# A change to a kernel

A Trainium2 kernel in Tile. Each change is traced through the code before it is run; then its result is given, and at the end why.

## The inputs

From the reference program:

~~~python
D_MODEL = 1024
BATCH = 1
SEQ = 512
DEPTH = 2
FOX_HEADS = 8
FOX_HEAD_DIM = 64
DIFF_HEADS = 4
DIFF_HEAD_DIM = 64
DIFF_V_DIM = 2 * DIFF_HEAD_DIM
FOX_WIDTH = FOX_HEADS * FOX_HEAD_DIM
DIFF_WIDTH = DIFF_HEADS * DIFF_V_DIM
MIX_WIDTH = FOX_WIDTH + DIFF_WIDTH
D_FF = 2816
Q_BLOCK = 128
ROPE_THETA = 10000.0
NORM_EPS = 1e-5
FFN_RES_WEIGHT = 0.5
IN_SPLITS = [FOX_WIDTH, FOX_WIDTH, FOX_WIDTH, FOX_HEADS,
             2 * DIFF_HEADS * DIFF_HEAD_DIM, 2 * DIFF_HEADS * DIFF_HEAD_DIM, DIFF_WIDTH]
IN_COLS = int(sum(IN_SPLITS))
IN_OFFSETS = [int(v) for v in np.cumsum(IN_SPLITS)[:-1]]
CHUNK = 64
RMS_EPS = 1e-6
M_HEADS = 4
M_HEAD_DIM = D_MODEL // 4
M_WIDTH = M_HEADS * M_HEAD_DIM
CONV_K = 4
P_GROUPS = 4
P_WINDOWS = (2, 4, 8, 16)
P_GROUP_DIM = D_MODEL // 4
P_WIDTH = P_GROUPS * P_GROUP_DIM
A_IN = 3 * M_WIDTH + 2 * M_HEADS + 2 * P_WIDTH
A_OUT_IN = M_WIDTH + P_WIDTH
C_HEADS = 8
QK_NOPE = 128
QK_ROPE = 64
QK_HEAD = QK_NOPE + QK_ROPE
V_HEAD = 128
def setup_inputs(seed=0):
    out = dict(first_inputs(seed))
    for name, value in second_inputs(seed + 1).items():
        if name != "x":
            out[name + "_2"] = value
    return out
def setup_inputs(seed=0):
    import zlib
    import numpy as np
    out = dict(_drawn_inputs(seed))
    spreads = {}
    factors = {'ffn1_norm': 3.072,
     'lambda_q2': 3.473,
     'diff_subln': 2.718,
     'ffn2_norm': 4.394,
     'a_norm_g_2': 2.756,
     'a_conv_b_2': 2.892,
     'a_head_norm_g_2': 7.653,
     'a_skip_2': 8.0,
     'c_norm_g_2': 8.0,
     'c_q_norm_g_2': 8.0,
     'c_kv_norm_g_2': 8.0,
     'c_qn_g_2': 8.0,
     'c_kn_g_2': 8.0}
    for name, (base, spread) in spreads.items():
        noise = np.random.default_rng([zlib.crc32(name.encode()), seed]).standard_normal(out[name].shape)
        drawn = base * np.exp(spread * noise) if base else spread * noise
        out[name] = __import__('jax').numpy.asarray(drawn.astype(out[name].dtype))
    for name, factor in factors.items():
        out[name] = (out[name] * factor).astype(out[name].dtype)
    return out
~~~

## The kernel

This version passes the check below. Parts that the changes do not touch are left out, as marked.

~~~python
import math
from contextlib import ExitStack
import numpy as np
import concourse.bass as bass
import concourse.tile as tile
from concourse import bass_utils, mybir
from concourse._compat import with_exitstack
F32 = mybir.dt.float32
F32R = mybir.dt.float32r
I32 = mybir.dt.int32
AF = mybir.ActivationFunctionType
ALU = mybir.AluOpType
ENG = mybir.EngineType
S = 512
D = 1024
KD = D // 128
DFF = 2816
KF = DFF // 128
KH = KF // 2
NB = S // 128
BIG = 1.0e30
TRI = [0, 512, 896, 1152]
TRI_N = 1280
WINDOWS = (2, 4, 8, 16)
TWO_PI = 2.0 * math.pi
class VecTable:
    def __init__(self):
        self.cols = {}
        self.items = []
        self.n = 0
    def add(self, name, n):
        self.cols[name] = self.n
        self.items.append(name)
        self.n += n
VT = VecTable()
# ... lines 36 to 52 left out
CONSTS = {}
_at = 0
for _n, _w in (
    ("ident", 128), ("maskT", 128), ("late", 128), ("chunk", 128), ("sel8", 8), ("sel16", 16), ("sel2", 4), ("rcnt", 4 * 16), ("cols", 8),
    ("tri", S), ("cos", S), ("sin", S), ("reset", S),
):
    CONSTS[_n] = (_at, _w)
    _at += _w
NCONST = _at
NSMALL = CONSTS["tri"][0]
def const_table():
    f = np.float32
    t = np.zeros((128, NCONST), f)
    def put(name, a, rows=128):
        o, w = CONSTS[name]
        t[:rows, o : o + w] = a
# ... lines 69 to 71 left out
    put("late", late)
    put("tri", np.concatenate([np.zeros((128, S - 128)), late], 1))
    put("chunk", np.where(p[None, :] // 64 > p[:, None] // 64, -BIG, 0.0))
    put("maskT", np.where(p[:, None] > p[None, :], -BIG, 0.0))
# ... lines 76 to 85 left out
    put("sel2", np.tile([1.0, 0.0, 0.0, 1.0], (128, 1)))
# ... lines 87 to 100 left out
PLAN = """
# ... lines 102 to 117 left out
PLAN_C = """
# ... lines 119 to 129 left out
class Weights:
    CH = 1024
    HF = 1024
    def __init__(self, nc, dram, raw_pool, pool):
        self.nc, self.dram, self.raw_pool, self.pool = nc, dram, raw_pool, pool
        self.blocks = []
        self.made = []
        self.at = 0
        self.loaded = 0
        self.halves = 0
        self.raw = {}
        self.hl = {}
        self.total = dram.shape[0] * self.CH
    def load_first(self):
        for c in range(2):
            t = self.raw_pool.tile([128, self.CH], F32, name=f"wr{c}", tag="wraw")
            self.raw[c] = t
            self.loaded += 1
            for s in self.pieces(c):
                self.nc.sync.dma_start(t[:, s], self.dram[c][:, s])
                yield
    def pieces(self, h):
        n = self.HF // 4 if h < 2 else self.HF
        return [slice(i, i + n) for i in range(0, self.HF, n)]
    def load_to(self, n):
        while self.loaded < min(n, self.dram.shape[0]):
            c = self.loaded
            t = self.raw_pool.tile([128, self.CH], F32, name=f"wr{c}", tag="wraw")
            self.nc.sync.dma_start(t, self.dram[c])
            self.raw[c] = t
            self.loaded += 1
    def split_to(self, n):
        per = self.CH // self.HF
        while self.halves < min(n, self.dram.shape[0] * per):
# ... lines 164 to 166 left out
            hi = self.pool.tile([128, self.HF], F32R, name=f"wh{h}", tag="whi")
            lo = self.pool.tile([128, self.HF], F32R, name=f"wl{h}", tag="wlo")
# ... lines 169 to 186 left out
        def get(k):
            o = start + k * width
            h, c = divmod(o, self.HF)
            assert c + width <= self.HF, (key, segs, c)
            hi, lo = self.hl[h]
            return hi[:, c : c + width], lo[:, c : c + width]
        return get
    def ahead(self):
        self.split_to(self.split_ahead)
@with_exitstack
def model(ctx: ExitStack, tc: tile.TileContext, a, out, weights_out, stop=None):
    nc = tc.nc
    V, A, G, PE = nc.vector, nc.scalar, nc.gpsimd, nc.tensor
    ctx.enter_context(tc.manual_schedule(engines={ENG.PE, ENG.SP}))
    cpool = ctx.enter_context(tc.tile_pool(name="cpool", bufs=1))
    gp = ctx.enter_context(tc.tile_pool(name="gp", bufs=1))
    wide = ctx.enter_context(tc.tile_pool(name="wide", bufs=1))
    rawp = ctx.enter_context(tc.tile_pool(name="rawp", bufs=3))
    wp = ctx.enter_context(tc.tile_pool(name="wp", bufs=3))
    ps_pool = ctx.enter_context(tc.tile_pool(name="psp", bufs=8, space=bass.MemoryType.PSUM))
    counter = [0]
    def nm(s):
        counter[0] += 1
        return f"{s}_{counter[0]}"
    NG = 61
    def T(s="t", w=S):
        return gp.tile([128, w], F32, name=nm(s), tag="g", bufs=NG)
    def R(s="r", w=S):
        return gp.tile([128, w], F32R, name=nm(s), tag="g", bufs=NG)
    def L(s, dt=F32):
        return gp.tile([128, TRI_N], dt, name=nm(s), tag="long", bufs=4)
    def C(s, w=8):
        return gp.tile([128, w], F32, name=nm(s), tag="col", bufs=40)
    def PS(s="ps"):
        return ps_pool.tile([128, S], F32, name=nm(s), tag="ps")
    def f(t):
        return t.bitcast(F32)
    vec = cpool.tile([128, VT.n], F32, name="vec")
    cst = cpool.tile([128, NSMALL], F32, name="cst")
    x = [cpool.tile([128, S], F32, name=f"x{k}") for k in range(KD)]
# ... lines 227 to 235 left out
    def const(name, rows=128):
        o, w = CONSTS[name]
        return cst[:rows, o : o + w]
    def col(name, k=0, rows=128):
        o = VT.cols[name] + k
        return vec[:rows, o : o + 1]
    def table(name):
        t = T(name)
        o, w = CONSTS[name]
        nc.sync.dma_start(t, a["consts"][:, o : o + w])
        return t
    ident = const("ident")
    ones = cpool.tile([128, 128], F32R, name="ones")
# ... lines 249 to 254 left out
    def act(out, in_, func, **kw):
        name = tables.get(func)
        if name is not None and name != loaded["set"]:
            by = A.preload_act_table_set(name).ins
            for i in loaded["users"]:
                order(by, i)
            loaded.update(set=name, by=by, users=[])
        ins = A.activation(out, in_, func, **kw).ins
        if name is not None:
            order(ins, loaded["by"])
            loaded["users"].append(ins)
        return ins
    def order(later, earlier):
        tc.add_manual_dep(later, earlier.name, mybir.DependencyInfo(mybir.DependencyClass.NoSync, mybir.DependencyReason.DATA), reason="table")
    start = []
    def mm3(ps, w, m, start, stop):
        PE.matmul(ps, w[0], m[0], start=start, stop=False)
        PE.matmul(ps, w[0], m[1], start=False, stop=False)
        PE.matmul(ps, w[1], m[0], start=False, stop=stop)
    def split(src, s="s", hi=None, lo=None, eng=V, heng=A):
        hi = R(s + "h") if hi is None else hi
        lo = R(s + "l") if lo is None else lo
        if heng is G:
            G.tensor_scalar(hi, src, 1.0, 1.0, ALU.mult, ALU.mult)
        else:
            act(hi, src, AF.Copy)
        eng.tensor_tensor(lo, src, f(hi), op=ALU.subtract)
        return hi, lo
    def colsums(ps, *srcs):
        for t in range(NB):
            for i, o in enumerate(srcs):
                PE.matmul(ps[:, t : t + 1], o[:, t * 128 : (t + 1) * 128], one_at(o), start=i == 0, stop=i == len(srcs) - 1)
        return ps[:, :NB]
    def one_at(o):
        b = o.base_partition()
        return f(ones[b : b + o.shape[0], 0:1])
    def rsqrt_cols(v):
        n = v.shape[-1]
        r, t = C("r", n), C("t", n)
        act(t, v, AF.Ln, scale=-2.0)
        act(r, t, AF.Exp, scale=-0.5)
        V.tensor_tensor(t, r, r, op=ALU.mult)
        V.tensor_tensor(t, t, v, op=ALU.mult)
        V.scalar_tensor_tensor(r, t, 1.5, r, op0=ALU.add, op1=ALU.mult)
        return r
    def half_mean(ps, n, eps):
        v = C("v", NB)
        V.tensor_scalar(v, ps, -0.5 / n, -0.5 * eps, ALU.mult, ALU.add)
        return v
    def spread(c):
        ps = PS("sp")
        for t in range(NB):
            PE.transpose(ps[:, t * 128 : (t + 1) * 128], c[:, t : t + 1].to_broadcast([128, 128]), ident)
        return ps
    class Norm:
        def __init__(self, gain, n, eps):
            self.gain, self.n, self.eps = gain, n, eps
            self.hl = []
            self.acc = None
        def add(self, src, k, square=True):
            hi, lo = R("nh"), R("nl")
            one = act(hi, src, AF.Copy, scale=self.gain(k))
            two = V.scalar_tensor_tensor(lo, src, self.gain(k), f(hi), op0=ALU.mult, op1=ALU.subtract).ins
            self.hl.append((hi, lo))
            if square:
                self.square(src, k)
            return one, two
        def square(self, src, k):
            sq = T("sq")
            act(sq, src, AF.Square)
            if self.acc is None:
                self.acc = sq
            else:
                eng = V if k == KD - 1 else G
                eng.tensor_tensor(self.acc, self.acc, sq, op=ALU.add)
        def squares(self):
            sq = [T("sq") for _ in range(KD)]
            for k in range(KD):
                act(sq[k], x[k], AF.Square)
                if k > 1:
                    (V if k % 2 else G).tensor_tensor(sq[k % 2], sq[k % 2], sq[k], op=ALU.add)
            V.tensor_tensor(sq[0], sq[0], sq[1], op=ALU.add)
            self.acc = sq[0]
        def sums(self):
            self.v = half_mean(colsums(PS("cs"), self.acc), self.n, self.eps)
            self.cols = rsqrt_cols(self.v)
        def finish(self):
            self.rstd = T("rstd")
            act(self.rstd, spread(self.cols), AF.Copy)
            return self.rstd
        def rc(self, t):
            return self.cols[:, t : t + 1]
    def mtile(blk, hl, ps=None, ks=None, first=True, last=True, nk=None):
        ps = PS("mt") if ps is None else ps
        ks = list(range(len(hl))) if ks is None else ks
        for i, k in enumerate(ks):
            mm3(ps, blk(k), hl[k], start=first and i == 0, stop=last and i == len(ks) - 1)
        return ps
    def pair_first(b0, b1, hl):
        p0, p1 = PS("pf"), PS("pf")
        n = len(hl)
        mtile(b0, hl, p0, range(n - 1), last=False)
        mtile(b1, hl, p1, range(n - 1), last=False)
        mtile(b0, hl, p0, [n - 1], first=False)
        mtile(b1, hl, p1, [n - 1], first=False)
        return p0, p1
    def pair_of_one(b, hl):
        ps = PS("pf"), PS("pf")
        for k, m in enumerate(hl):
            w = b(k)
            for i, p in enumerate(ps):
                mm3(p, [t[:, i * 128 : (i + 1) * 128] for t in w], m, start=k == 0, stop=k == len(hl) - 1)
        return ps
    def ffn(nrm, kgu, kdn, l, nxt):
        rst = [None]
        def weights(j):
            return ws.take((kgu, l), 0, KD, [(j * 128, 128)]), ws.take((kgu, l), 0, KD, [(DFF + j * 128, 128)])
        def hidden(pg, pu):
            z, u = T("z"), T("u")
            V.tensor_tensor(z, pg, rst[0], op=ALU.mult)
            act(z, z, AF.Silu)
            V.tensor_tensor(u, pu, rst[0], op=ALU.mult)
            V.tensor_tensor(u, z, u, op=ALU.mult)
            return split(u, "hid")
        def first_two():
            p0 = pair_of_one(ws.take((kgu, l), 0, KD, [(0, 128), (DFF, 128)]), nrm.hl)
            if nrm.acc is None:
                nrm.squares()
            b1 = weights(1)
            pg = mtile(b1[0], nrm.hl)
            nrm.sums()
            pu = mtile(b1[1], nrm.hl)
            rst[0] = nrm.finish()
            h = [hidden(*p0), hidden(pg, pu)]
            ws.ahead()
            return h
        def gate_up(j):
            b = weights(j)
            r = hidden(mtile(b[0], nrm.hl), mtile(b[1], nrm.hl))
            ws.ahead()
            return r
        def down(m, half, hid):
            b = ws.take((kdn, l), half * KH * 128, KH, [(m * 128, 128)])
            ps = mtile(b, hid)
            V.scalar_tensor_tensor(x[m], ps, 0.5, x[m], op0=ALU.mult, op1=ALU.add)
            if half == 1:
                nxt.add(x[m], m)
            ws.ahead()
# ... lines 403 to 412 left out
    def vecgain(name):
        return lambda k: col(name, k)
    def finish_early():
        for k in range(KD):
            nc.sync.dma_start(out[:, k, :], x[k])
# ... lines 418 to 430 left out
    def rotate(ps, cos, sin):
        t1, t2 = T("t1"), T("t2")
        for j in range(4):
            act(t2[32 * j : 32 * j + 32], ps[32 * (j ^ 1) : 32 * (j ^ 1) + 32], AF.Copy)
        V.tensor_tensor(t1, ps, cos, op=ALU.mult)
        G.tensor_tensor(t2, t2, sin, op=ALU.mult)
        V.tensor_tensor(t1, t1, t2, op=ALU.add)
        return t1
    NAT = [0, 128, 384, 768]
    GROUPS = [[0], [1], [2, 3]]
    class Attention:
        def __init__(self, comps, scale, v, dv, bias=None, mask=None, mask_r=None, lam=None):
            self.comps, self.scale, self.v, self.dv = comps, scale, v, dv
            self.bias, self.mask, self.mask_r, self.lam = bias, mask, mask_r, lam
            self.kscale = None
            self.P = []
            self.rs = []
        def scores(self, c):
            qk = self.comps[c]
            banks = {3: (PS("sc"), 0)}
            banks[2] = (PS("sc"), 0)
            p = PS("sc")
            banks[1], banks[0] = (p, 128), (p, 0)
            P = L("P")
            self.P.append(P)
            m, rs = C("m"), C("rs")
            self.rs.append(rs)
            for qb in range(NB):
                ps, o = banks[qb]
                n = (qb + 1) * 128
                for i, (q, k) in enumerate(qk):
                    PE.matmul(ps[:, o : o + n], q[:, qb * 128 : n], k[:, :n], start=i == 0, stop=i == len(qk) - 1 and self.mask_r is None)
                if self.mask_r is not None:
                    PE.matmul(ps[:, o + n - 128 : o + n], ident_r, self.mask_r, start=False, stop=True)
            for qb in range(NB):
                ps, o = banks[qb]
                n = (qb + 1) * 128
                s = ps[:, o : o + n]
                dst = P[:, NAT[qb] : NAT[qb] + n]
                mc, rc = m[:, qb : qb + 1], rs[:, qb : qb + 1]
                if self.kscale is None:
                    bias = self.bias[:, :n] if self.bias is not None else self.mask[:, S - n :]
                    V.tensor_tensor_reduce(dst, s, bias, -self.scale, 3.0e38, ALU.add, ALU.min, mc)
                    act(dst, dst, AF.Exp, bias=mc, scale=-1.0, accum_out=rc)
                else:
                    V.tensor_tensor_reduce(dst, s, self.kscale[:, :n], self.qscale(qb), -3.0e38, ALU.mult, ALU.max, mc)
                    V.tensor_scalar(mc, mc, -1.0, None, ALU.mult)
                    act(dst, dst, AF.Exp, bias=mc, accum_out=rc)
                V.reciprocal(rc, rc)
                if len(self.comps) == 1:
                    G.tensor_scalar(dst, dst, rc, 1.0, ALU.mult, ALU.mult)
                elif c == 1:
                    p0 = self.P[0][:, NAT[qb] : NAT[qb] + n]
                    G.tensor_scalar(dst, dst, rc, self.lam, ALU.mult, ALU.mult)
                    V.scalar_tensor_tensor(p0, p0, self.rs[0][:, qb : qb + 1], dst, op0=ALU.mult, op1=ALU.subtract)
        def transposes(self):
            P = self.P[0]
            self.PT = L("PTh", F32R), L("PTl", F32R)
            for grp in GROUPS:
                ps = PS("tr")
                o = 0
                for kb in grp:
                    for qb in range(kb, NB):
                        PE.transpose(ps[:, o : o + 128], P[:, NAT[qb] + kb * 128 : NAT[qb] + kb * 128 + 128], ident)
                        o += 128
                sl = slice(TRI[grp[0]], TRI[grp[0]] + o)
                split(ps[:, :o], hi=self.PT[0][:, sl], lo=self.PT[1][:, sl])
        def step(self, s):
            {"S": lambda: self.scores(0), "s": lambda: self.scores(1), "T": self.transposes, "P": self.pv, "Q": self.done2, "N": self.done3}[s]()
        def done2(self):
            pass
        def done3(self):
            pass
        def pv(self):
            ps = PS("pv")
            for kb in range(NB):
                sl = slice(TRI[kb], TRI[kb] + S - kb * 128)
                mm3(ps[: self.dv, kb * 128 :], self.v(kb), [t[:, sl] for t in self.PT], kb == 0, kb == NB - 1)
            self.o = ps
            self.done(ps)
    def thirds(q, k):
        return [(q[0], k[0]), (q[0], k[1]), (q[1], k[0])]
    def run_heads(heads, fills):
        prev = late = None
        for h, head in enumerate(heads):
            for c in range(len(head.comps)):
                head.scores(c)
                if c == 0:
                    if late is not None:
                        late.done2()
                    if prev is not None:
                        prev.transposes()
                for fn in fills[h][c]:
                    fn()
            if late is not None:
                late.done3()
            if prev is not None:
                prev.pv()
            for fn in fills[h][-1]:
                fn()
            late, prev = prev, head
        return late, prev
    lam_t = T("lam")
    nc.sync.dma_start(lam_t, a["lam"].rearrange("p a b -> p (a b)"))
    lam_s = cpool.tile([128, 4], F32, name="lam_s")
    lam_c = [cpool.tile([128, 1], F32, name=f"lam{l}") for l in range(2)]
    def lambdas():
        scr = T("lams")
        for i in range(4):
            V.tensor_tensor_reduce(scr[:, :64], lam_t[:, 128 * i : 128 * i + 64], lam_t[:, 128 * i + 64 : 128 * i + 128], 1.0, 0.0, ALU.mult, ALU.add, lam_s[:, i : i + 1])
        act(lam_s, lam_s, AF.Exp)
        for l in range(2):
            init = 0.8 - 0.6 * math.exp(-0.3 * l)
            V.scalar_tensor_tensor(lam_c[l], lam_s[:, 2 * l : 2 * l + 1], init, lam_s[:, 2 * l + 1 : 2 * l + 2], op0=ALU.add, op1=ALU.subtract)
    sel8 = cpool.tile([128, 8], F32R, name="sel8")
    ident_r = cpool.tile([128, 128], F32R, name="ident_r")
    sel16 = cpool.tile([128, 16], F32R, name="sel16")
    sel2 = cpool.tile([128, 4], F32R, name="sel2")
    chunk_r = cpool.tile([128, 128], F32R, name="chunk_r")
    late_r = cpool.tile([128, 128], F32R, name="late_r")
    def small_constants():
        for t, src in ((sel8, const("sel8")), (ident_r, ident), (sel16, const("sel16")), (sel2, const("sel2")), (chunk_r, const("chunk")), (late_r, const("late"))):
            one = act(t, src, AF.Copy)
            if start:
                order(one, start[0])
    def stacked_weights(src, n, at, name):
        w = T(name, KD * n).rearrange("p (k n) -> p k n", n=n)
        nc.sync.dma_start(w, src)
        m = at + n
        s = wide.tile([128, KD * m], F32R, name=nm(name), tag="stacked")
        G.memset(f(s), 0.0)
        s = s.rearrange("p (k n) -> p k n", n=m)
        split(w, hi=s[:, :, :n], lo=s[:, :, at:])
        return s
    def stacked(ps, w, n, at, hl, ks):
        for k in ks:
            hi, lo = hl[k]
            both = lambda: PE.matmul(ps[: at + n], w[:, k, :], hi, start=k == 0, stop=k == KD - 1)
            if k == 0:
                both()
            PE.matmul(ps[:n], w[:, k, :n], lo, start=False, stop=False)
            if k > 0:
                both()
    def residual(x_m, ps):
        V.tensor_tensor(x_m, ps, x_m, op=ALU.add)
    def mixer(nrm, l, nxt):
        key = ("w_in", l)
        lam_init = 0.8 - 0.6 * math.exp(-0.3 * l)
        fq, fk, dq, dk = [None] * 4, [None] * 4, [None] * 4, [None] * 4
        fv, dv = {}, {}
        o = [None] * KD
        st = {}
        gw = stacked_weights(a["ffw"][l], 8, 32, "ffw")
        st["tri"], cos, sin = table("tri"), table("cos"), table("sin")
        def blk(c0):
            return ws.take(key, 0, KD, [(c0, 128)])
        def halves(r):
            return slice(64 * r, 64 * r + 64), slice(64 - 64 * r, 128 - 64 * r)
        def operands(dst, i, z):
            if dst is fq or dst is dq:
                dst[i] = R("q"), R("q")
                for r in range(2):
                    own, other = halves(r)
                    split(z[own], hi=dst[i][r][own], lo=dst[i][r][other], eng=G, heng=A)
            else:
                dst[i] = R("k"), R("k"), R("kl")
                for r in range(2):
                    own, other = halves(r)
                    split(z[own], hi=dst[i][r][own], lo=dst[i][2][own], eng=G, heng=A)
                for r in range(2):
                    own, other = halves(r)
                    act(dst[i][r][other], z[own], AF.Copy)
        def pair(q, k, r):
            own, _ = halves(r)
            return [(q[r], k[r]), (q[r][own], k[2][own])]
        def plain(dst, i, ps):
            z = T("z")
            V.tensor_tensor(z, ps, st["rst"], op=ALU.mult)
            operands(dst, i, z)
        def rope(dst, i, ps):
            t = rotate(ps, st["cos"], st["sin"])
            return lambda: operands(dst, i, t)
        def project(dst, i, c0, evict):
            hold = {}
            def part(j):
                def go():
                    if j == 0:
                        hold["b"], hold["p"] = blk(c0), PS("mt")
                    mtile(hold["b"], nrm.hl, hold["p"], ks=(2 * j, 2 * j + 1), first=j == 0, last=j == 3)
                    if j == 3:
                        hold["later"] = evict(dst, i, hold["p"])
                        ws.ahead()
                return go
            return [part(j) for j in range(4)] + [lambda: hold["later"] and hold["later"]()]
        def stack(dst, t, i, ps):
            dst[t, i] = R("vs")
            s = dst[t, i].rearrange("p (h c d) -> p h c d", c=2, d=64)
            src = ps.rearrange("p (h d) -> p h d", d=64)
            act(s[:, :, 0], src, AF.Copy, scale=st["rc"](t))
            V.scalar_tensor_tensor(s[:, :, 1], src, st["rc"](t), f(s[:, :, 0]), op0=ALU.mult, op1=ALU.subtract)
        def apart(dst, t, i, ps):
            dst[t, i] = R("vs")
            hi, lo = dst[t, i][:, :256], dst[t, i][:, 256:]
            act(hi, ps, AF.Copy, scale=st["rc"](t))
            V.scalar_tensor_tensor(lo, ps, st["rc"](t), f(hi), op0=ALU.mult, op1=ALU.subtract)
        def values(dst, i, c0, evict):
            hold = {}
            def part(t):
                def go():
                    if t == 0:
                        hold["b"] = ws.take(key, 0, KD, [(c0 + 256 * i, 256)])
                    ps = PS("v")[:, :256]
                    for k in range(KD):
                        mm3(ps, [y[:, t * 128 : (t + 1) * 128] for y in nrm.hl[k]], hold["b"](k), k == 0, k == KD - 1)
                    evict(dst, t, i, ps)
                    if t % 2:
                        ws.ahead()
                return go
            return [part(t) for t in range(NB)]
        def gates(ps):
            t = T("ff")[:8]
            act(t, ps[32:40], AF.Copy)
            V.tensor_tensor(t, ps[:8], t, op=ALU.add)
            V.tensor_tensor(t, t, st["rst"][:8], op=ALU.mult)
            V.tensor_scalar(t, t, col(("forget_bias", l), 0, 8), None, ALU.add)
            log_sigmoid(t, 8)
            cum = T("cum")[:8]
            V.tensor_tensor_scan(cum, t, t, 0.0, ALU.add, ALU.bypass)
            cr = R("cr")
            G.memset(f(cr)[:40], 0.0)
            split(cum, hi=cr[0:8], lo=cr[32:40])
            st["cr"] = cr
        def fox_bias(h):
            ps = PS("cb")
            PE.matmul(ps, sel8[:40, h : h + 1].to_broadcast([40, 128]), st["cr"][:40], start=True, stop=True)
            nb = T("nb")
            act(nb, ps, AF.Copy)
            return nb
        class Fox(Attention):
            def __init__(self, h):
                self.h = h
                super().__init__([None], 0.125, None, 64, mask_r=late_r)
            def scores(self, c):
                i, r = divmod(self.h, 2)
                self.comps = [pair(fq[i], fk[i], r)]
                self.bias = fox_bias(self.h)
                super().scores(c)
            def pv(self):
                ps = PS("pv")
                n, c = divmod(self.h, 4)
                for kb in range(NB):
                    sl = slice(TRI[kb], TRI[kb] + S - kb * 128)
                    v, d = fv[kb, n][:, 128 * c : 128 * c + 128], ps[:, kb * 128 :]
                    both = lambda: PE.matmul(d, v, self.PT[0][:, sl], start=kb == 0, stop=kb == NB - 1)
                    if kb == 0:
                        both()
                    PE.matmul(d[:64], v[:, :64], self.PT[1][:, sl], start=False, stop=False)
                    if kb > 0:
                        both()
                i, r = divmod(self.h, 2)
                rows = slice(64 * r, 64 * r + 64)
                if r == 0:
                    o[i] = R("oh"), R("ol")
                t = T("fo")
                act(t[rows], ps[64:], AF.Copy)
                V.tensor_tensor(t[rows], ps[:64], t[rows], op=ALU.add)
                split(t[rows], hi=o[i][0][rows], lo=o[i][1][rows], eng=G)
        class Diff(Attention):
            def __init__(self, h):
                self.h = h
                super().__init__([None, None], 0.125, None, 128, mask=st["tri"], lam=lam_c[l])
            def scores(self, c):
                self.comps[c] = pair(dq[self.h], dk[self.h], c)
                n, r = divmod(self.h, 2)
                self.v = lambda kb: [dv[kb, n][:, at : at + 128] for at in (128 * r, 256 + 128 * r)]
                super().scores(c)
            def done(self, ps):
                self.y = T("dy")
                act(self.y, ps, AF.Copy)
                self.sq = T("dsq")
                act(self.sq, ps, AF.Square)
            def done2(self):
                self.r = rsqrt_cols(half_mean(colsums(PS("cs"), self.sq), 128, 1e-5))
            def done3(self):
                V.scalar_tensor_tensor(self.y, self.y, st["subln"], spread(self.r), op0=ALU.mult, op1=ALU.mult)
                o[4 + self.h] = split(self.y, "od")
        p0, p1 = pair_first(blk(0), blk(512), nrm.hl)
        pg = PS("ff")
        stacked(pg, gw, 8, 32, nrm.hl, range(4))
        nrm.sums()
        stacked(pg, gw, 8, 32, nrm.hl, range(4, KD))
        st["rst"] = nrm.finish()
        st["rc"] = nrm.rc
        gates(pg)
        plain(fq, 0, p0)
        plain(fk, 0, p1)
        if l == 0:
            lambdas()
        st["subln"] = C("subln", 1)
        V.tensor_scalar(st["subln"], col(("diff_subln", l)), 1.0 - lam_init, None, ALU.mult)
        st["cos"], st["sin"] = T("cosr"), T("sinr")
        V.tensor_tensor(st["cos"], cos, st["rst"], op=ALU.mult)
        V.tensor_tensor(st["sin"], sin, st["rst"], op=ALU.mult)
        def wout_a(m):
            def go():
                b = ws.take(("w_out", l), 0, 4, [(m * 128, 128)])
                residual(x[m], mtile(b, o[:4], ks=range(4)))
                ws.ahead()
            return go
        work, heads = {}, {}
        for i in range(2):
            work[f"fv{i}"] = values(fv, i, 1024, stack)
            work[f"dv{i}"] = values(dv, i, 2568, apart)
        for i in range(4):
            work[f"fq{i}"] = project(fq, i, 128 * i, plain)
            work[f"fk{i}"] = project(fk, i, 512 + 128 * i, plain)
            work[f"dq{i}"] = project(dq, i, 1544 + 128 * i, rope)
            work[f"dk{i}"] = project(dk, i, 2056 + 128 * i, rope)
            heads[f"D{i}"] = Diff(i)
        for h in range(8):
            heads[f"F{h}"] = Fox(h)
        for m in range(KD):
            work[f"w{m}"] = [wout_a(m)]
        for token in PLAN.split():
            name, _, i = token.partition(".")
            if name in heads:
                heads[name].step(i)
            else:
                work[name][int(i or 0)]()
        last = heads["D3"]
        blks = {}
        def part_b(m, ks, ps=None):
            if m not in blks:
                blks[m] = ws.take(("w_out", l), 512, 4, [(m * 128, 128)])
            b = blks[m]
            return mtile(lambda k: b(k - 4), o, ps, ks=ks, first=4 in ks, last=7 in ks)
        pss = [part_b(0, [4, 5, 6])]
        last.done2()
        pss += [part_b(m, [4, 5, 6]) for m in (1, 2)]
        last.done3()
        pss += [part_b(m, [4, 5, 6]) for m in (3, 4)]
        for m in range(KD):
            if m < 5:
                part_b(m, [7], pss[m])
            else:
                pss.append(part_b(m, [4, 5, 6, 7]))
            residual(x[m], pss[m])
            nxt.add(x[m], m)
            ws.ahead()
    class ChainedNorm(Norm):
        def __init__(self, g1, g2):
            super().__init__(g2, D, 1e-6)
            self.g1 = g1
            self.acc1 = None
        def add(self, src, k):
            sq = T("sq")
            act(sq, src, AF.Square)
            if self.acc1 is None:
                self.acc1 = sq
            else:
                G.tensor_tensor(self.acc1, self.acc1, sq, op=ALU.add)
            V.tensor_scalar(src, src, self.g1(k), None, ALU.mult)
            super().add(src, k)
        def sums(self):
            self.cols1 = rsqrt_cols(half_mean(colsums(PS("cs"), self.acc1), D, 1e-5))
            t = C("t", NB)
            V.tensor_tensor(t, self.cols1, self.cols1, op=ALU.mult)
            V.tensor_tensor(t, colsums(PS("cs"), self.acc), t, op=ALU.mult)
            self.cols = rsqrt_cols(half_mean(t, D, 1e-6))
            V.tensor_tensor(self.cols, self.cols, self.cols1, op=ALU.mult)
        def finish(self):
            r1 = T("rstd1")
            act(r1, spread(self.cols1), AF.Copy)
            for k in range(KD):
                G.tensor_tensor(x[k], x[k], r1, op=ALU.mult)
            return super().finish()
    def angles():
        cols = const("cols")
        pi = gp.tile([128, S], I32, name=nm("pos"), tag="g", bufs=NG)
        nc.sync.dma_start(pi, a["pos"][0].partition_broadcast(128))
        ang, k, kh = T("ang"), T("kk"), T("kh")
        V.tensor_copy(ang, pi)
        V.tensor_scalar(ang, ang, cols[:, 0:1], None, ALU.mult)
        magic = 12582912.0
        V.tensor_scalar(k, ang, 1.0 / TWO_PI, cols[:, 1:2], ALU.mult, ALU.add)
        V.tensor_scalar(k, k, magic, None, ALU.add)
        V.tensor_scalar(k, k, magic, None, ALU.subtract)
        V.tensor_scalar(kh, k, 1.0 / 4096.0, magic, ALU.mult, ALU.add)
        V.tensor_scalar(kh, kh, magic, 4096.0, ALU.subtract, ALU.mult)
        V.tensor_tensor(k, k, kh, op=ALU.subtract)
        c1 = math.floor(TWO_PI * 512) / 512
        c2 = math.floor((TWO_PI - c1) * 2.0**21) / 2.0**21
        c3 = TWO_PI - c1 - c2
        for c in (c1, c2, c3):
            for t in (kh, k):
                V.scalar_tensor_tensor(ang, t, -c, ang, op0=ALU.mult, op1=ALU.add)
        V.tensor_scalar(ang, ang, cols[:, 2:3], None, ALU.add)
        lim = float(np.nextafter(np.float32(math.pi), np.float32(0)))
        V.tensor_scalar(ang, ang, lim, -lim, ALU.min, ALU.max)
        act(ang, ang, AF.Sin)
        cos, sin = T("cosp"), T("sinp")
        for j in range(4):
            d, sn, cs = slice(32 * j, 32 * j + 32), slice(64 * (j // 2), 64 * (j // 2) + 32), slice(64 * (j // 2) + 32, 64 * (j // 2) + 64)
            act(cos[d], ang[cs], AF.Copy)
            act(sin[d], ang[sn], AF.Copy, scale=1.0 if j % 2 else -1.0)
        return cos, sin
    def layer_a(nrm, nxt):
        key = ("a_w_in_2", 0)
        st = {}
        yb, ya = [None] * KD, [None] * KD
        reset = table("reset")
        maskT_r = R("maskTr", 128)
        act(maskT_r, const("maskT"), AF.Copy)
        gw = stacked_weights(a["agw"], 48, 64, "agw")
        def blk(c0):
            return ws.take(key, 0, KD, [(c0, 128)])
        def scaled(ps, s):
            z = T(s)
            V.tensor_tensor(z, ps, st["rst"], op=ALU.mult)
            return z
        def pool_mix(i, ps):
            g = i // 2
            w = WINDOWS[g]
            xs = scaled(ps, "xp")
            s = xs
            for sh in (1, 2, 4, 8)[: g + 1]:
                t = T("pw")
                G.tensor_tensor(t[:, sh:], s[:, sh:], s[:, : S - sh], op=ALU.add)
                G.tensor_copy(t[:, :sh], s[:, :sh])
                s = t
            G.tensor_tensor(s[:, : w - 1], s[:, : w - 1], const("rcnt")[:, g * 16 : g * 16 + w - 1], op=ALU.mult)
            G.tensor_scalar(s, s, 1.0 / w, 1.0, ALU.mult, ALU.mult)
            G.tensor_tensor(s, s, xs, op=ALU.subtract)
            return split(s, "mix", eng=G, heng=G)
        def pool_out(g, mix, zs):
            for m in range(2):
                b = ws.take(("a_pool_w_2", (0, g)), 0, 2, [(m * 128, 128)])
                ps = mtile(b, mix[2 * g : 2 * g + 2])
                i = 2 * g + m
                V.scalar_tensor_tensor(zs[i], ps, col("a_pool_scale_2", i), zs[i], op0=ALU.mult, op1=ALU.mult)
                yb[i] = split(zs[i], "yb")
        def silu(ps, fn=AF.Silu):
            z = scaled(ps, "zs")
            act(z, z, fn)
            return z
        mix, zs = [None] * KD, [None] * KD
# ... lines 877 to 882 left out
        p5 = mtile(blk(3080 + 5 * 128), nrm.hl)
        st["rst"] = nrm.finish()
        for i, p in ((6, p6), (7, p7), (4, p4), (5, p5)):
            mix[i] = pool_mix(i, p)
# ... lines 887 to 896 left out
        V.tensor_tensor(ig, ps[32:48], ig, op=ALU.add)
        V.tensor_tensor(lf, lf, st["rst"][:16], op=ALU.mult)
        V.tensor_scalar(lf, lf, col("b_f", 0, 16), None, ALU.add)
        V.tensor_tensor(ig, ig, st["rst"][:16], op=ALU.mult)
        V.tensor_scalar(ig, ig, col("b_i", 0, 16), None, ALU.add)
        log_sigmoid(lf, 16)
# ... lines 903 to 923 left out
        def head_x(h):
# ... lines 925 to 927 left out
            for i in (2 * h, 2 * h + 1):
                z = scaled(mtile(blk(i * 128), nrm.hl), "xm")
                hd.xm.append(split(z, "xm"))
                y = T("xc")
                act(y, z, AF.Identity, bias=col("a_conv_b_2", i), scale=col(("a_conv_w_2", 3), i))
                for j in range(1, 4):
                    V.scalar_tensor_tensor(y[:, j:], z[:, : S - j], col(("a_conv_w_2", 3 - j), i), y[:, j:], op0=ALU.mult, op1=ALU.add)
# ... lines 935 to 954 left out
        def head_scores(hd):
            h = hd.h
            W = L("W")
            hd.P = L("Ph", F32R), L("Pl", F32R)
            for sb in range(NB):
                n = S - sb * 128
                pb = PS("xb")
                r = h * 4 + sb
                PE.matmul(pb[:, :n], sel16[:48, r : r + 1].to_broadcast([48, 128]), xr[:48, sb * 128 :], start=True, stop=False)
                PE.matmul(pb[:, :128], ident_r, maskT_r, start=False, stop=True)
                w = W[:, TRI[sb] : TRI[sb] + n]
                act(w, pb[:, :n], AF.Exp, bias=bcol[:, 16 * sb + r : 16 * sb + r + 1])
                ps = PS("sT")
                for k in range(2):
# ... lines 969 to 972 left out
        def head_num(hd):
            num = [PS("num") for _ in range(2)]
            den, pe = PS("den"), PS("em")
            PE.matmul(pe, sel16[:48, 4 * hd.h : 4 * hd.h + 1].to_broadcast([48, 128]), em[:48], start=True, stop=True)
            emb = T("emb")
            act(emb, pe, AF.Copy)
# ... lines 979 to 1003 left out
        def head_om(hd):
            hd.om = []
            for i in (2 * hd.h, 2 * hd.h + 1):
                hd.om.append(silu(mtile(blk(1024 + i * 128), nrm.hl), AF.Sigmoid))
                ws.ahead()
        def head_zm(hd):
            hd.zm = []
            for i in (2 * hd.h, 2 * hd.h + 1):
                hd.zm.append(silu(mtile(blk(2056 + i * 128), nrm.hl)))
                ws.ahead()
        def head_norm(hd):
            hd.r = rsqrt_cols(half_mean(colsums(PS("cs"), hd.sq), 256, 1e-6))
        def head_out(hd):
            r = spread(hd.r)
            for m in range(2):
                i = 2 * hd.h + m
                y = hd.y[m]
                V.scalar_tensor_tensor(y, y, col("a_head_norm_g_2", i), r, op0=ALU.mult, op1=ALU.mult)
                V.scalar_tensor_tensor(y, hd.xc[m], col("a_skip_2", i), y, op0=ALU.mult, op1=ALU.add)
                G.tensor_tensor(y, y, hd.zm[m], op=ALU.mult)
                ya[i] = split(y, "ya")
        def wout(m, r0, ops):
            b = ws.take(("a_w_out_2", 0), r0 * 128, len(ops), [(m * 128, 128)])
            residual(x[m], mtile(b, ops))
            ws.ahead()
# ... lines 1029 to 1066 left out
    def layer_c(nrm, cos, sin):
        key = ("c_w_in_2", 0)
        H = 8
        q, k, qr, qsq, ksq_, rows_, rqk, kb_, z, o = ([None] * H for _ in range(10))
        rsq, v = [None] * 4, [None] * 4
        def blk(segs, nk=KD, name=key, r0=0):
            return ws.take(name, r0, nk, segs)
        def cblk(c0):
            return blk([(c0, 128)])
        def zproj(h):
            hold = {}
            def first():
                hold["b"], hold["p"] = cblk(704 + 128 * h), PS("z")
                mtile(hold["b"], nrm.hl, hold["p"], ks=range(4), last=False)
            def second():
                mtile(hold["b"], nrm.hl, hold["p"], ks=range(4, KD), first=False)
                z[h] = T("z")
                V.tensor_tensor(z[h], hold["p"], nrm.rstd, op=ALU.mult)
                act(z[h], z[h], AF.Silu)
                ws.ahead()
            return [first, second]
# ... lines 1088 to 1100 left out
        SQ = 192.0**0.5
# ... lines 1102 to 1156 left out
        def gained(ps, g, s):
            hi, lo = R(s + "h"), R(s + "l")
            act(hi, ps, AF.Copy, scale=g)
            V.scalar_tensor_tensor(lo, ps, g, f(hi), op0=ALU.mult, op1=ALU.subtract)
            sq = T("sq")
            act(sq, ps, AF.Square)
            return hi, lo, sq
        def key_(h):
            k[h] = gained(mtile(blk([(h * 256, 128)], 2, ("c_w_ukv_2", 0)), nkv.hl), col("kn_nope"), "k")
            ksq_[h] = split(k[h][2], "ksq", eng=G, heng=G)
        def nope(h):
            q[h] = gained(mtile(blk([(h * 192, 128)], 3, ("c_w_uq_2", 0)), nq.hl), qgain, "q")
            rows = slice(64 * (h % 2), 64 * (h % 2) + 64)
            G.tensor_tensor(q[h][2][rows], q[h][2][rows], rsq[h // 2][rows], op=ALU.add)
            qsq[h] = split(q[h][2], "qsq", eng=G, heng=G)
            ws.ahead()
        def rot(p):
            segs = [((2 * p + r) * 192 + 128, 64) for r in range(2)]
            ps = mtile(blk(segs, 3, ("c_w_uq_2", 0)), nq.hl)
            rsq[p] = T("rsq")
            act(rsq[p], ps, AF.Square)
            t = rotate(ps, cos, sin)
            for r in range(2):
                a_, b_ = slice(64 * r, 64 * r + 64), slice(64 - 64 * r, 128 - 64 * r)
                qr[2 * p + r] = R("qr")
                split(t[a_], hi=qr[2 * p + r][a_], lo=qr[2 * p + r][b_])
        def sums(h):
            ps = PS("qk")
            for i, (s_, j) in enumerate(((s_, j) for j, sq in ((0, qsq[h]), (1, ksq_[h])) for s_ in sq)):
                PE.matmul(ps[:2], sel2[:, 2 * j : 2 * j + 2], s_, start=i == 0, stop=i == 3)
            rows_[h] = T("qkr")
            act(rows_[h][:2], ps[:2], AF.Copy)
        def stats(h):
            ps = PS("qkc")
            for t in range(NB):
                PE.transpose(ps[:, 2 * t : 2 * t + 2], rows_[h][:2, t * 128 : (t + 1) * 128], ident[:2, :2])
            v_ = C("v", 2 * NB)
            V.scalar_tensor_tensor(v_, ps[:, : 2 * NB], -0.5, B, op0=ALU.mult, op1=ALU.add)
            rqk[h] = rsqrt_cols(v_)
        def key_scale(h):
            kb_[h] = T("kb")
            act(kb_[h], spread(rqk[h][:, 1 : 2 * NB : 2]), AF.Copy)
        class Mla(Attention):
            def __init__(self, h):
                self.h = h
                super().__init__([None], None, None, 128, mask_r=chunk_r)
            def scores(self, c):
                h = self.h
                p, r = divmod(h, 2)
                rows = slice(64 * r, 64 * r + 64)
                self.comps[0] = thirds(q[h], k[h]) + [(qr[h], kr[0]), (qr[h][rows], kr[1][rows])]
                self.kscale = kb_[h]
                self.qscale = lambda qb: rqk[h][:, 2 * qb : 2 * qb + 1]
                self.v = lambda kb: [t[:, (kb % 2) * 256 + r * 128 : (kb % 2) * 256 + r * 128 + 128] for t in v[p][kb // 2]]
                super().scores(c)
            def done(self, ps):
                t = z[self.h]
                V.tensor_tensor(t, ps, t, op=ALU.mult)
                o[self.h] = split(t, "o", eng=G)
        blks = {}
        def wout(m, ks, ps=None, last=True):
            g = ks[0] // 4
            if (m, g) not in blks:
                blks[m, g] = ws.take(("c_w_out_2", 0), g * 512, 4, [(m * 128, 128)])
            b = blks[m, g]
            ps = mtile(lambda i: b(i - 4 * g), o, ps, ks=ks, first=ks[0] % 4 == 0, last=last)
            if last:
                residual(x[m], ps)
                ws.ahead()
            return ps
        pss = {}
        def part_b(m):
            pss[m] = wout(m, [4, 5, 6], last=False)
# ... lines 1230 to 1293 left out
    at = 0
# ... lines 1295 to 1308 left out
    per = Weights.CH // 128
# ... lines 1310 to 1312 left out
    def put(name, v):
        v = np.asarray(v, np.float32)
        n = v.size // 128
        if n == 0:
            t[: v.size, VT.cols[name]] = v
        else:
            t[:, VT.cols[name] : VT.cols[name] + n] = v.reshape(n, 128).T
# ... lines 1320 to 1337 left out
N_CHUNKS = 423
# ... lines 1339 to 1353 left out
def kernel(_stop=None, _prog=None, **inputs):
# ... lines 1355 to 1359 left out
    a = {n: nc.dram_tensor(n, v.shape, mybir.dt.from_np(v.dtype), kind="ExternalInput").ap() for n, v in arrays.items()}
    a["W"] = nc.dram_tensor("W", (N_CHUNKS, 128, Weights.CH), F32, kind="ExternalInput").ap()
    out = nc.dram_tensor("out_0_dram", (128, KD, S), F32, kind="ExternalOutput").ap()
# ... lines 1363 to 1372 left out
~~~

## The check

Each version is built for the chip and then run in the instruction-level simulator with its race detector on. The run must end, and the outputs must be finite and agree with the reference within bounds. A version can fail by a data race, a semaphore race, a deadlock, NaN or inf, wrong values, a read of memory that it has not written, or a refusal by the build. The simulator fills memory that was never written with NaN and refuses most reads of bytes that still belong to an earlier tile. Tile gives a tile its slot at its first write; tiles of one tag take their slots in the order in which the code first writes them, while other ready work may be reordered; a deadlock over slots is found when the kernel is built.

## Change 1, to the kernel above

~~~diff
--- before.py
+++ after.py
@@ -657,7 +657,7 @@
             cum = T("cum")[:8]
             V.tensor_tensor_scan(cum, t, t, 0.0, ALU.add, ALU.bypass)
             cr = R("cr")
-            G.memset(f(cr)[:40], 0.0)
+            G.memset(f(cr), 0.0)
             split(cum, hi=cr[0:8], lo=cr[32:40])
             st["cr"] = cr
         def fox_bias(h):
@@ -669,11 +669,10 @@
         class Fox(Attention):
             def __init__(self, h):
                 self.h = h
-                super().__init__([None], 0.125, None, 64, mask_r=late_r)
+                super().__init__([None], 0.125, None, 64, mask=st["tri"])
             def scores(self, c):
                 i, r = divmod(self.h, 2)
-                self.comps = [pair(fq[i], fk[i], r)]
-                self.bias = fox_bias(self.h)
+                self.comps = [[(sel8[:, self.h : self.h + 1].to_broadcast([128, S]), st["cr"])] + pair(fq[i], fk[i], r)]
                 super().scores(c)
             def pv(self):
                 ps = PS("pv")
~~~

### Trace

1. The hunks.
- Hunk 1: `G.memset(f(cr)[:40], 0.0)` becomes `G.memset(f(cr), 0.0)`. It touches tile `cr`, tag "g", [128, 512], now all 128 partitions.
- Hunk 2a: `Fox.__init__` passes `mask=st["tri"]` in place of `mask_r=late_r`. The mask matmul into the "sc" banks goes; VectorE reads `st["tri"]`.
- Hunk 2b: `fox_bias` is no longer called (one "cb" PSUM tile and one "nb" tile fewer per head). `comps[0]` gains a first pair: q = `sel8[:, h:h+1].to_broadcast([128, S])`, k = `st["cr"]`.

2. Hunk 1. Are all bytes of `cr` written before a 128-row read? The memset writes partitions 0..127, 2 KiB each, on GpSimd into SBUF, which is legal. `split(cum, hi=cr[0:8], lo=cr[32:40])` then overwrites rows 0..7 and 32..39; Tile orders these writes after the memset. Rows 8..31 and 40..127 hold zero. `gates(pg)` runs before the PLAN loop, so `st["cr"]` exists when `scores` reads it.

3. Is `sel8` written on rows 40..127, which are newly read? `small_constants` runs `act(t, src, AF.Copy)` with `sel8` [128, 8] and `const("sel8")` at rows=128, so the whole tile is written. The table starts as `np.zeros((128, NCONST), f)`, and any finite value in rows 40..127 meets a zero row of `cr`. The `put` of "sel8" and the loads of `cst` are left out and are not guessed at.

4. The removed `fox_bias`: stationary `sel8[:40, h:h+1].to_broadcast([40, 128])`, moving `cr[:40]`. Output element (p, j) = sum over r of sel8[r, h]·cr[r, j], the same for every p. Call it b[j]. It was copied to `nb` and added in `tensor_tensor_reduce(dst, s, bias, -self.scale, ...)` with `ALU.add`, giving (s + b)·(−0.125). The removed waits are ScalarE's copy on the matmul and VectorE's on `nb`; those tiles no longer exist.

5. The new matmul, `PE.matmul(ps[:, o : o + n], q[:, qb * 128 : n], k[:, :n], start=i == 0, ...)`.
- qb=0: bank p, o=0, n=128; q[:, 0:128], `cr[:, :128]`, output columns 0..127.
- qb=1: bank p, o=128, n=256; q[:, 128:256], output columns 128..383.
- qb=3: own bank, n=512; q[:, 384:512], `cr[:, :512]`.
The stationary is [128, 128] with step 0, the moving operand [128, n], both F32R from partition 0, n ≤ 512. Element (p, j) is again b[j]. The two score matmuls add to it, so PSUM holds b + s before the scale of −0.125, the same quantity as in step 4.

6. Is the stationary legal? It is a slice of a broadcast view: step 0 times offset 384 still addresses column h, inside the tile and 4-byte aligned. Partitions come from dim 0 alone, as the Trainium skill's page "SBUF — State Buffer" requires. K=128 and M=128 fill the array. Each slice has the form of `c[:, t : t + 1].to_broadcast([128, 128])`. Whether the builder accepts slicing such a view is not printed; the Trainium skill does not say.

7. Accumulation flags. With three pairs, i=0 has start=True; `stop=i == len(qk) - 1 and self.mask_r is None` is now True at i=2. The `mask_r` matmul that carried stop is skipped, so each group still closes once. In the shared bank p, qb=0's three matmuls precede qb=1's start. The Trainium skill's page "PSUM — Partial Sum Buffer" states that a first matmul clears written-bits and not data, and that matmuls complete in program order. Columns 0..127 receive no later matmul, so their sums survive.

8. Row tiles. For odd h, `q[r][own]` starts at partition 64 with 64 rows and follows the full-row `(q[r], k[r])` matmul, its old neighbour. The new matmul is full-row and stands before that one, so no pair of disjoint row tiles writes one bank.

9. The mask. `self.bias` stays None, so `bias = self.mask[:, S - n :]`. "tri" is 384 zero columns followed by `late`. qb=0 reads columns 384..511, qb=1 256..511, qb=3 0..511. `late` always lands on the last 128 columns, where `ident_r`·`late_r` put it before. The sum (s + b + late)·(−0.125) is unchanged up to rounding order. `st["tri"]` is loaded by `table("tri")` before `Fox(h)` is built in the same `mixer` call.

10. Slots. `tri` was already held for the Diff heads and `cr` for every Fox head. PLAN is left out, so whether a Fox head follows the last Diff scores is unseen; at worst one "g" slot of 61 lives longer, while each Fox head drops an `nb` tile that lived through its scores. Each head's `scores` needs three PSUM slots, one fewer than before. `cr` is now read until qb=3, a dependency Tile tracks.

11. Weighing. No certain fault was found. The riskiest new access is the 128-row read of `cr` against the sliced broadcast of `sel8`, closed by `G.memset(f(cr), 0.0)` and the full copy in `small_constants`. A builder refusal of the sliced view or a slot cycle remains a small possibility. The version is expected to pass.

Verdict before the run: it passes the check (chance of passing: 88 in 100).

### Result

The version passed the check.

## Why change 1 passed

A near version failed with a data race:

~~~text
PsumBankConflict: PSUM bank conflict (core 0): PE WRITE(sc_273_3125) and the earlier PE WRITE(sc_273_3125) both use PSUM bank 1, partitions 0-31, and nothing orders them: the earlier instruction is PE instruction #1942 and engine PE is only synchronized with PE instructions through #1856. PSUM collision: two Tensor Engine matmuls from different row tiles (stationary operands at SBUF partitions 64 and 0, tiling mode 64x128) write the same PSUM bank quadrant (partitions 0-127 and 0-127) without ordering. The PE array runs different row tiles of one tiling mode concurrently; on trn2 this is NRT error 1004 (PSUM_COLLISION) at 4 or more fp32 columns per matmul and silently wrong sums at 1-2 colum [cut]
~~~

From that version to this one:

~~~diff
--- before.py
+++ after.py
@@ -658,5 +658,5 @@
             V.tensor_tensor_scan(cum, t, t, 0.0, ALU.add, ALU.bypass)
             cr = R("cr")
-            G.memset(f(cr)[:40], 0.0)
+            G.memset(f(cr), 0.0)
             split(cum, hi=cr[0:8], lo=cr[32:40])
             st["cr"] = cr
@@ -673,5 +673,5 @@
             def scores(self, c):
                 i, r = divmod(self.h, 2)
-                self.comps = [pair(fq[i], fk[i], r) + [(sel8[:40, self.h : self.h + 1].to_broadcast([40, S]), st["cr"][:40])]]
+                self.comps = [[(sel8[:, self.h : self.h + 1].to_broadcast([128, S]), st["cr"])] + pair(fq[i], fk[i], r)]
                 super().scores(c)
             def pv(self):
~~~

The weak place is the "sc" bank of an odd Fox head, where `pair` ends with `(q[r][own], k[2][own])`, a 64-row matmul whose stationary starts at partition 64. The deciding rule stands in the message and in the Trainium skill's page "PSUM — Partial Sum Buffer", which agree: different row tiles of one tiling mode must not write one bank quadrant unordered.

The near version appended `sel8[:40, ...]` against `st["cr"][:40]`, 40 rows from partition 0, directly after that matmul. The message names an "sc" tile, stationaries at partitions 64 and 0 and mode 64x128, so these two are the pair: no other matmul of fewer than 128 rows writes that tile. In the original kernel the 40-row matmul wrote its own `PS("cb")` tile, and the other writers of the "sc" bank were 128-row matmuls.

This version uses `sel8[:, self.h : self.h + 1].to_broadcast([128, S])` with all of `st["cr"]`, so a head's only partial-row matmuls start at one partition. `G.memset(f(cr), 0.0)` supplies zeros for rows 40..127, which keeps the sum and makes the read valid. Moving the 40-row matmul first without widening it would likely still collide in the shared bank `p`, where qb=1's first matmul follows qb=0's last (not run). The pass is a simulator result; the chip was not run.

The trace in hindsight. Step 8 decided the case: it checked the partition-64 matmul and noted that the new one is full-row. Step 2 closed the wider read of `cr`. Step 11 ranked that read as riskiest, while the near version's run points at the row-tile pairing. Step 8 did not spell out the qb=0 to qb=1 boundary in bank `p`; the 128-row form covers it too.

Step 3 rested on the left-out `put` of "sel8" and loads of `cst`, step 10 on the left-out PLAN, and step 6 left the builder's handling of a sliced broadcast open. The result settles the slice and the slot cycle for the build, and the values for the simulator.

To carry over. When a matmul is folded into an existing PSUM accumulation group, list the start partition and row count of every stationary that writes that bank, for each parity of head and across groups sharing the bank. If an operand is widened to 128 rows, check who writes the added rows.
